# A change to a kernel

A Trainium2 kernel in raw Bass for eight cores. Each change is traced through the code before it is run; then its result is given, and at the end why.

## The inputs

From the reference program:

~~~python
D_MODEL = 1024
BATCH = 8
SEQ = 4096
DEPTH = 1
DA_HEADS = 4
DA_V_DIM = D_MODEL // (2 * DA_HEADS)
DA_HEAD_DIM = DA_V_DIM // 2
A_QK = DA_HEADS * 2 * DA_HEAD_DIM
A_V = DA_HEADS * DA_V_DIM
Q_BLOCK = 128
GLA_HEADS = 4
GLA_DV = D_MODEL // (2 * GLA_HEADS)
GLA_DK = GLA_DV // 2
B_QK = GLA_HEADS * GLA_DK
B_V = GLA_HEADS * GLA_DV
GLA_GATE_RANK = 16
GLA_TAU = 16.0
GLA_CHUNK = 64
RMS_EPS = 1e-6
SPLITS = (A_QK, A_QK, A_V, A_V,
          B_QK, B_QK, B_V, B_V, GLA_GATE_RANK,
          D_MODEL, D_MODEL)
D_IN = sum(SPLITS)
kernel_name = 'hybrid_diffattn_gla_gated_merge'
def setup_inputs(seed: int = 0) -> dict:
    key = jax.random.key(seed)
    ks = jax.random.split(key, 16)
    L = DEPTH
    nrm = jax.random.normal
    f32 = jnp.float32
    return {
        'x': nrm(ks[0], (BATCH, SEQ, D_MODEL), f32),
        'g_pre': 1.0 + 0.05 * nrm(ks[1], (L, D_MODEL), f32),
        'w_in': nrm(ks[2], (L, D_MODEL, D_IN), f32) * D_MODEL ** -0.5,
        'lam_q1': 0.1 * nrm(ks[3], (L, DA_HEAD_DIM), f32),
        'lam_k1': 0.1 * nrm(ks[4], (L, DA_HEAD_DIM), f32),
        'lam_q2': 0.1 * nrm(ks[5], (L, DA_HEAD_DIM), f32),
        'lam_k2': 0.1 * nrm(ks[6], (L, DA_HEAD_DIM), f32),
        'g_sub_a': 1.0 + 0.05 * nrm(ks[7], (L, DA_V_DIM), f32),
        'w_alpha': nrm(ks[8], (L, GLA_GATE_RANK, B_QK), f32) * GLA_GATE_RANK ** -0.5,
        'b_alpha': 0.1 * nrm(ks[9], (L, B_QK), f32),
        'g_sub_b': 1.0 + 0.05 * nrm(ks[10], (L, GLA_DV), f32),
        'w_up_a': nrm(ks[11], (L, A_V, D_MODEL), f32) * A_V ** -0.5,
        'w_up_b': nrm(ks[12], (L, B_V, D_MODEL), f32) * B_V ** -0.5,
        'w_out': nrm(ks[13], (L, D_MODEL, D_MODEL), f32) * D_MODEL ** -0.5,
        'g_post': 1.0 + 0.05 * nrm(ks[14], (L, D_MODEL), f32),
    }
~~~

## The kernel

This version passes the check below. Parts that the changes do not touch are left out, as marked.

~~~python
import math
from contextlib import ExitStack
import numpy as np
import ml_dtypes
import concourse.bass as bass
import concourse.mybir as mybir
from concourse.bass_utils import run_bass_kernel_spmd
F32 = mybir.dt.float32
BF16 = mybir.dt.bfloat16
AF = mybir.ActivationFunctionType
ALU = mybir.AluOpType
AX = mybir.AxisListType
S = 4096
D = 1024
T = 512
NT = S // T
DIN = 5648
# ... lines 18 to 20 left out
C_QA, C_KA, C_VA, C_ZA, C_QB, C_KB, C_VB, C_ZB, C_LR, C_GA, C_GB = 0, 512, 1024, 1536, 2048, 2304, 2560, 3072, 3584, 3600, 4624
NEG = -30000.0
# ... lines 23 to 25 left out
class _Op:
    __slots__ = ("eng", "fn", "deps", "is_dma", "sem", "val", "needs_inc", "seq", "know")
    def __init__(self, eng, fn, is_dma):
# ... lines 29 to 32 left out
        self.sem = None
# ... lines 34 to 37 left out
class _Prog:
# ... lines 39 to 44 left out
    def op(self, eng, fn, reads=(), writes=(), dma=None):
        o = _Op(eng, fn, dma is not None)
        deps = {}
        for k in reads:
            w = self.last_writer.get(k)
            if w is not None:
                deps[id(w)] = w
        for k in writes:
            w = self.last_writer.get(k)
            if w is not None:
                deps[id(w)] = w
            for r in self.readers.get(k, ()):
                deps[id(r)] = r
        o.deps = list(deps.values())
        for k in reads:
            self.readers.setdefault(k, []).append(o)
        for k in writes:
            self.last_writer[k] = o
            self.readers[k] = []
        if dma is not None:
            o.sem = dma
            if dma not in self.dma_slots:
                self.dma_slots.append(dma)
        o.seq = len(self.ops)
        self.ops.append(o)
        return o
    def emit(self, block_engines, sems):
# ... lines 72 to 80 left out
        for o in ops:
            if o.is_dma:
                slot = o.sem
                dcnt[slot] = dcnt.get(slot, 0) + 16
                o.sem = slot
                o.val = dcnt[slot]
            elif o.needs_inc:
                cnt[o.eng] += 1
                o.sem = o.eng
# ... lines 90 to 93 left out
        for o in ops:
            mine = held[o.eng]
            need = {}
            for d in o.deps:
                if (not d.is_dma) and d.eng == o.eng and o.eng not in same:
                    continue
                if d.val > need.get(d.sem, (0, None))[0]:
                    need[d.sem] = (d.val, d)
# ... lines 102 to 112 left out
        def make(eng_name):
            my_ops = [o for o in ops if o.eng == eng_name]
            def body(e):
                for o in my_ops:
# ... lines 117 to 121 left out
                    for s, v in on_ins:
                        if ins is None:
                            e.wait_ge(sems[s], v)
                        else:
                            ins.wait_op(sems[s], v, "sem-ge")
                    if o.needs_inc and ins is not None:
                        ins.then_inc(sems[o.sem], 16 if o.is_dma else 1)
            return body
        for eng_name, deco in block_engines.items():
            deco(make(eng_name))
def _build(ntiles=NT):
    nc = bass.Bass("TRN2", target_bir_lowering=False)
    def din(name, shape, dt=F32):
        return nc.dram_tensor(name, shape, dt, kind="ExternalInput").ap()
    x = din("x", [S, D])
    w_in = din("w_in", [D, DIN])
# ... lines 138 to 144 stand in the diff
    ident_d = din("ident", [128, 128], BF16)
    tri_d = din("tri", [128, 128], BF16)
    negm_d = din("negmask", [128, 128], BF16)
    ef_d = din("eftab", [128, 4])
    rmask_d = din("resetmask", [128, 512], BF16)
    out = nc.dram_tensor("out", [S, D], F32, kind="ExternalOutput").ap()
    wsc = nc.dram_tensor("wsc", [30, 128, PCOL], BF16).ap()
    P = _Prog()
    with ExitStack() as es:
        def SB(name, shape, dt):
            return es.enter_context(nc.sbuf_tensor("sb_" + name, shape, dt))
        def PSM(name, shape, dt):
            return es.enter_context(nc.psum_tensor("ps_" + name, shape, dt))
# ... lines 158 to 165 stand in the diff
        QT = [SB(f"QT{i}", [128, 4, T], BF16) for i in range(2)]
        yT = SB("yT", [128, 8, T], BF16)
        szB = yT[:, 0:4, :]
        khT = yT[:, 4:6, :]
# ... lines 170 to 172 left out
        gtB = SB("gtB", [128, 4, 128], BF16)
# ... lines 174 to 177 left out
        khat = SB("khat", [128, 4, 2, 128], BF16)
        scr = SB("scr", [128, 6, 512], F32)
        PT = [SB(f"PT{i}", [128, 2, 512], BF16) for i in range(2)]
        ztmp = SB("ztmp", [128, 512], F32)
# ... lines 182 to 188 stand in the diff
        ATs = SB("ATs", [128, 4, 128], BF16)
        ident = SB("ident", [128, 128], BF16)
        tri = SB("tri", [128, 128], BF16)
        negm = SB("negm", [128, 128], BF16)
        eft = SB("eft", [128, 4], F32)
        rmask = SB("rmask", [128, 512], BF16)
        gpost = SB("gpost", [128, D], F32)
        smalls = SB("smalls", [128, 12], F32)
# ... lines 197 to 205 left out
        ssb = SB("ssb", [128, 16], F32)
        rsb = SB("rsb", [128, 16], F32)
        rstdb = SB("rstdb", [128, 16], F32)
        ssz = SB("ssz", [128, 64], F32)
        rsz = SB("rsz", [128, 32], F32)
        rstdz = SB("rstdz", [128, 32], F32)
        rz = SB("rz", [128, 8], F32)
        gl = [scr[:, 0, :], scr[:, 1, :]]
        cum = [scr[:, 2, :], scr[:, 3, :]]
# ... lines 215 to 227 stand in the diff
        _build.sbuf_left = nc.sbuf_bytes_remaining
        block = es.enter_context(nc.Block())
        BANK = {"q0": psQ[0], "q1": psQ[1], "q2": psQ[2], "f0": psF[0], "f1": psF[1], "a0": poa[0], "a1": poa[1], "a2": poa[2]}
        idle_banks = ["f0", "f1", "q0", "q1", "q2"]
# ... lines 232 to 239 left out
        def bview(b):
            return BANK[b][:, :].bitcast(BF16).rearrange("p (k c) -> p k c", c=128)
        def mm(out_, lhsT, rhs, start, stop, reads, writes, **kw):
            P.op("pe", lambda e: e.matmul(out=out_, lhsT=lhsT, rhs=rhs, start=start, stop=stop, **kw), reads=reads, writes=writes)
        def dve(fn, reads, writes):
            P.op("dve", fn, reads=reads, writes=writes)
        def act(fn, reads, writes):
            P.op("act", fn, reads=reads, writes=writes)
        def pool(fn, reads, writes):
            P.op("pool", fn, reads=reads, writes=writes)
        def consts(eng, sem, items):
            for dst, src, key in items:
                P.op(eng, lambda e, dst=dst, src=src: e.dma_start(out=dst, in_=src), writes=[key], dma=sem)
# ... lines 253 to 259 stand in the diff
                xseq += [4 * t + s for s in range(4)]
        for t in range(1, ntiles):
            xseq += [4 * (t - 1) + s for s in range(4)]
# ... lines 263 to 269 stand in the diff
        def xbuf(i):
            return XPRO[i] if i < 7 else XBUF[(i - 7) % 3]
        x_owner = {}
        def x_load(done=None):
            if done is not None:
                del x_owner[done]
            while xst["loaded"] < len(xseq):
                i = xst["loaded"]
                ap, keys, sem = xbuf(i)
                if sem in x_owner or i >= xst["limit"]:
                    return
                x_owner[sem] = i
                xst["loaded"] += 1
                g = xseq[i]
                P.op("sp", lambda e, ap=ap, g=g: e.dma_start(out=ap, in_=x[g * 128:(g + 1) * 128, :]), writes=keys, dma=sem)
        def x_take(g):
            i = xst["used"]
            assert xseq[i] == g and i < xst["loaded"]
# ... lines 288 to 297 stand in the diff
        pool(lambda e: e.memset(stbf[:], 0.0), [], ["stbf"])
        pool(lambda e: e.memset(lamrow[:], 1.0), [], ["lamrow"])
        def setup_small():
            dve(lambda e: e.tensor_tensor(out=lamt[:, 0:64], in0=lamv_st[:, 0:64], in1=lamv_st[:, 64:128], op=ALU.mult), [], ["oaf"])
            dve(lambda e: e.tensor_tensor(out=lamt[:, 64:128], in0=lamv_st[:, 128:192], in1=lamv_st[:, 192:256], op=ALU.mult), [], ["oaf"])
            dve(lambda e: e.reduce_sum(out=lams[:, 0:2], in_=lamt.rearrange("p (a b) -> p a b", a=2), axis=AX.X), ["oaf"], ["lams01", "oaf"])
            act(lambda e: e.activation(out=lams[:, 2:4], in_=lams[:, 0:2], func=AF.Exp), ["lams01"], ["lams23"])
            dve(lambda e: e.tensor_tensor(out=lams[:, 4:5], in0=lams[:, 3:4], in1=lams[:, 2:3], op=ALU.subtract), ["lams23"], ["nlam"])
            dve(lambda e: e.tensor_scalar(out=lams[:, 4:5], in0=lams[:, 4:5], scalar1=-LAM_INIT, scalar2=None, op0=ALU.add),
                ["nlam"], ["nlam"])
            dve(lambda e: e.tensor_copy(out=lamrow[:].rearrange("p (a m) -> p a m", m=2)[:, :, 1],
# ... lines 309 to 317 stand in the diff
        stgK = [KT[:, i // 2, 2048 + (i % 2) * 1024:2048 + (i % 2 + 1) * 1024].bitcast(F32) for i in range(8)]
        sctr = [0]
        cctr = [0]
        def stage_load(src_ap, split):
# ... lines 322 to 326 left out
            P.op("sp", lambda e: e.dma_start(out=dst, in_=src_ap), writes=[f"stg{i}"], dma=f"stg{i}")
            return i
        def conv(dst_ap, src_ap, stg, key, scale_ap, scale_c):
            rd = [f"stg{stg}"] + (["smalls"] if scale_ap is not None else [])
# ... lines 331 to 345 left out
        for nm, col in (("QA", C_QA), ("KA", C_KA)):
            piece(nm + "0", "fm", col)
            piece(nm + "1", "fm", col + 256)
        for nm, col in (("VA", C_VA), ("ZA", C_ZA), ("VB", C_VB), ("ZB", C_ZB)):
# ... lines 350 to 359 left out
        def conv_piece(pid, slot):
# ... lines 361 to 365 left out
            if kind == "fm":
                col = args[0]
                for k2 in range(4):
                    i = stage_load(w_in[k2 * 256:(k2 + 1) * 256, col:col + 256].rearrange("(k p) c -> p k c", p=128), 2)
                    for k in range(2):
                        kc = 2 * k2 + k
                        convs.append((base[:, kc * 256:(kc + 1) * 256], stgK[i][:, k * 256:(k + 1) * 256], i, wk(k2),
                                      smalls[:, kc:kc + 1], 1.0))
            elif kind == "tm":
                col, half = args
                for k in range(4):
                    kc = 4 * half + k
# ... lines 378 to 385 left out
            else:
                for k in range(2):
                    kc = 2 * args[0] + k
                    for hh in range(2):
                        i = stage_load(w_out[kc * 128:(kc + 1) * 128, hh * 512:(hh + 1) * 512], 1)
                        convs.append((base[:, k * 1024 + hh * 512:k * 1024 + (hh + 1) * 512], stgK[i], i, wk(k * 2 + hh), None, 0.5))
            def finish():
                for c in convs:
                    conv(*c)
                P.op("pool", lambda e: e.dma_start(out=wsc[pid], in_=base), reads=[wk(n) for n in range(4)], writes=[f"wsc{pid}"],
                     dma=f"wst{slot}")
            return finish
        QKV = ["QA0", "QA1", "KA0", "KA1", "VA0", "VA1"]
        SEQ_Z = ["ZA0", "ZA1"]
# ... lines 400 to 406 stand in the diff
        wst = {"loaded": 0, "acq": 0, "seen": set()}
        pend = []
        def flush(keep):
            while len(pend) > keep:
                pend.pop(0)[1]()
        def emit_load():
            i = wst["loaded"]
            if i >= len(wseq):
                flush(0)
                return
            pid = PINDEX[wseq[i]]
            slot = i % NPIECE
            if pid not in wst["seen"]:
                wst["seen"].add(pid)
                flush(1)
                pend.append((i, conv_piece(pid, slot)))
            else:
                flush(max(len(pend) - 1, 0))
                P.op("sp", lambda e: e.dma_start(out=wring[:, slot, :], in_=wsc[pid]), reads=[f"wsc{pid}"],
                     writes=[f"w{slot}_{n}" for n in range(4)], dma=f"wld{slot}")
            wst["loaded"] += 1
        def acquire(name):
            i = wst["acq"]
            assert wseq[i] == name, (wseq[i], name)
            assert i < wst["loaded"], name
            while pend and pend[0][0] <= i:
                flush(len(pend) - 1)
            wst["acq"] += 1
            return i % NPIECE
        def release(n=1):
            for _ in range(n):
                emit_load()
        def chain(n, one, evict, cost=0.26):
            st = {}
            def part(lo, hi, last):
                def f():
                    if lo == 0:
                        st["b"] = bank_take()
                    for k in range(lo, hi):
                        one(st["b"], k, k == 0, k == n - 1)
                    if last:
                        evict(st["b"])
                        bank_give(st["b"])
                return f
            if n <= 4:
                return [(cost * n, part(0, n, True), False)]
            return [(cost * 4, part(0, 4, False), True), (cost * (n - 4), part(4, n, True), False)]
# ... lines 454 to 459 left out
        def before(units, fn):
            c, f0, mid = units[0]
            def f():
                fn()
                f0()
            return [(c, f, mid)] + units[1:]
        def hkeys(t):
            return [f"hT{t % 2}_{s}" for s in range(4)]
        def fm_chain(t, slot_of, jj, evict):
            h = hT[t % 2]
            def one(b, k, st_, sp_):
                sl = slot_of()
                mm(BANK[b][:, :], wring[:, sl, k * 256 + jj * 128:k * 256 + (jj + 1) * 128], h[:, k, :], st_, sp_,
                   [f"w{sl}_{k // 2}"] + hkeys(t), [b])
            return chain(8, one, evict)
        def fm_piece(ts, name, evict):
            st = {}
            units = []
# ... lines 478 to 484 left out
        def tm_chunk(ts, names, evict):
            units = []
            st = {}
            for t in ts:
                for s in range(4):
                    def one(b, k, st_, sp_, s=s, t=t):
                        sl = st["sl"][k // 4]
                        kk = k % 4
                        mm(BANK[b][:, :], hT[t % 2][:, k, s * 128:(s + 1) * 128], wring[:, sl, kk * 512:(kk + 1) * 512], st_, sp_,
                           [f"w{sl}_{kk}", f"hT{t % 2}_{s}"], [b])
                    units += chain(8, one, lambda b, s=s, t=t: evict(t, s, b))
            return then(before(units, lambda: st.update(sl=[acquire(n) for n in names])), lambda: release(2))
        def a_stat(t, s):
            g = 4 * t + s
            ap, keys, _ = a_buf[g] = x_take(g)
# ... lines 500 to 506 left out
        def a_norm(t, s):
            g = 4 * t + s
            ap, keys, sem = a_buf[g]
            dve(lambda e: e.tensor_scalar(out=hb[g % 2][:], in0=ap, scalar1=rstd[:, g:g + 1], scalar2=None, op0=ALU.mult),
                keys + [f"rstd{g}"], [f"hb{g % 2}"])
            x_load(sem)
        def a_tr(t, s):
# ... lines 514 to 516 left out
            for kc in range(8):
                P.op("pe", lambda e, kc=kc: e.transpose(out=v[:, kc, :], in_=hb[g % 2][:, kc * 128:(kc + 1) * 128], identity=ident[:]),
                     reads=[f"hb{g % 2}", "ident"], writes=[b])
# ... lines 520 to 524 left out
        def ev_q(t, j, b):
            dve(lambda e: e.tensor_scalar(out=QT[t % 2][:, j, :], in0=BANK[b][:, :], scalar1=0.125, scalar2=None, op0=ALU.mult),
                [b], [f"QT{t % 2}_{j}"])
        def ev_k(t, j, b):
            dve(lambda e: e.tensor_copy(out=KT[:, j, t * T:(t + 1) * T], in_=BANK[b][:, :]),
                [b], [f"KT{j}_{t}"] + ([f"stg{i}" for i in range(8)] if t == 4 else []))
        def ev_v(t, s, b):
            g = 4 * t + s
            dve(lambda e: e.tensor_tensor(out=V[:, g, :, 0:128], in0=BANK[b][:, :].rearrange("p (h c) -> p h c", c=128),
                                          in1=eft[:, :].unsqueeze(2).to_broadcast([128, 4, 128]), op=ALU.mult),
                [b, "eft"], [f"V{g}"])
        def u_qkv(t):
            return (fm_chunk(t, QKV[0:2], lambda j, b: ev_q(t, j, b)) + fm_chunk(t, QKV[2:4], lambda j, b: ev_k(t, j, b))
                    + tm_chunk([t], QKV[4:6], ev_v))
        def u_silu(t, names, dst, dkey):
            def ev(t_, s, b):
                act(lambda e: e.activation(out=ztmp[:], in_=BANK[b][:, :], func=AF.Tanh, scale=0.5), [b], ["ztmp"])
                dve(lambda e: e.scalar_tensor_tensor(out=dst[:, s, :], in0=ztmp[:], scalar=1.0, in1=BANK[b][:, :],
                                                     op0=ALU.add, op1=ALU.mult), [b, "ztmp"], dkey(s))
            return tm_chunk([t], names, ev)
        def u_za(t):
# ... lines 546 to 555 stand in the diff
                    mm(BANK[b][:, :], walpha[:, c * 128:(c + 1) * 128], lrT, True, True, ["walpha", "gtB"], [b])
                    act(lambda e: e.activation(out=gl[c], in_=BANK[b][:, :], func=AF.Exp, scale=-1.0, bias=nbal[:, c:c + 1]),
                        [b, "nbal"], [f"s{c}"])
                return f
            def soft():
                for c in range(2):
                    act(lambda e, c=c: e.activation(out=gl[c], in_=gl[c], func=AF.Ln, bias=1.0, scale=1.0), [f"s{c}"], [f"s{c}"])
                for c in range(2):
                    dve(lambda e, c=c: e.tensor_tensor_scan(out=cum[c], data0=rmask[:, :], data1=gl[c], initial=0.0,
                                                            op0=ALU.mult, op1=ALU.add), [f"s{c}", "rmask"], [f"s{2 + c}"])
            def decay():
                for c in range(2):
                    act(lambda e, c=c: e.activation(out=eb[c], in_=cum[c], func=AF.Exp, scale=-1.0 / 16.0), [f"s{2 + c}"], [f"s{4 + c}"])
                    act(lambda e, c=c: e.activation(out=cum[c], in_=cum[c], func=AF.Exp, scale=1.0 / 16.0), [f"s{2 + c}"], [f"s{2 + c}"])
                for c in range(2):
                    dve(lambda e, c=c: e.tensor_copy(out=eblast[:, c, :], in_=eb[c].rearrange("p (s j) -> p s j", j=128)[:, :, 127]),
# ... lines 572 to 596 left out
        def g_khat():
            b = falloc()
            v = bview(b)
            for s in range(4):
                for c in range(2):
                    P.op("pe", lambda e, s=s, c=c: e.transpose(out=v[:, c * 4 + s, :], in_=khT[:, c, s * 128:(s + 1) * 128],
                                                               identity=ident[:]), reads=[f"yT{4 + c}", "ident"], writes=[b])
            dve(lambda e: e.tensor_copy(out=khat[:].rearrange("p s c j -> p c s j"), in_=v.rearrange("p (c s) j -> p c s j", c=2)),
                [b], ["khat"])
        def g_at(s):
            b = falloc()
            for c in range(2):
                mm(BANK[b][:, c * 256:(c + 1) * 256], ktT[:, c, s * 128:(s + 1) * 128], qtT[:, c, :, s * 128:(s + 1) * 128], True, True,
                   [f"ktT{c}", f"qtT{c}"], [b])
            dve(lambda e: e.tensor_tensor(out=ATs[:], in0=BANK[b][:, :].rearrange("p (h q) -> p h q", h=4),
                                          in1=tri[:].unsqueeze(1).to_broadcast([128, 4, 128]), op=ALU.mult), [b, "tri"], ["ATs"])
        def g_o(s):
            b = falloc()
            for hd in range(4):
                c, hh = hd // 2, hd % 2
# ... lines 617 to 623 stand in the diff
                mm(BANK[b][:, c * 256:(c + 1) * 256], khat[:, s, c, :], vb[:, s, c * 256:(c + 1) * 256], True, True,
                   ["khat", f"vb{s}"], [b])
            for c in range(2):
                for hh in range(2):
                    r = slice(64 * hh, 64 * hh + 64)
                    dve(lambda e, c=c, hh=hh, r=r: e.scalar_tensor_tensor(
                        out=state[r, c, :], in0=state[r, c, :], scalar=eblast[r, c, s:s + 1],
                        in1=BANK[b][r, c * 256 + hh * 128:c * 256 + (hh + 1) * 128], op0=ALU.mult, op1=ALU.add),
# ... lines 632 to 656 stand in the diff
            for hd in range(4):
                P.op("pe", lambda e, hd=hd: e.transpose(out=v[:, hd, :], in_=gtB[:, hd, :], identity=ident[:]),
                     reads=["gtB", "ident"], writes=[b])
            dve(lambda e: e.tensor_copy(out=gbT[:, :, s * 128:(s + 1) * 128], in_=v[:, 0:4, :]), [b], [f"gbT{s}"])
        GB_KEYS = [f"gbT{s}" for s in range(4)]
        def u_e(t):
            units = []
            head = []
            ga = gaT[t % 2]
            ga_keys = [f"gaT{t % 2}_{h}" for h in range(4)]
            ta = [scr[:, 0, :], scr[:, 1, :]]
            tb = [scr[:, 2, :], scr[:, 3, :]]
            for p_ in range(4):
                st = {}
                gates = []
                for j in range(2):
                    for nm, dst, key in (("a", ta[j], f"s{j}"), ("b", tb[j], f"s{2 + j}")):
                        def ev(b, dst=dst, key=key):
                            act(lambda e: e.activation(out=dst, in_=BANK[b][:, :], func=AF.Tanh, scale=0.5), [b], [key])
# ... lines 676 to 680 left out
                if p_ == 0:
                    head = gates
                else:
                    units += gates
                for j in range(2):
                    jj = 2 * p_ + j
# ... lines 687 to 703 left out
                    if j == 0:
                        ua = before(ua, lambda st=st, p_=p_: (drain_posts(), st.update(u=acquire(f"U{p_}"))))
                    ub = chain(4, one_b, ev_b)
                    if j == 1:
                        ub = then(ub, release)
                    units += ua + ub
            return head, units
        posts = []
        def run_post():
            if posts:
                posts.pop(0)()
        def drain_posts():
            while posts:
                run_post()
        def u_f(t):
            units = []
            st = {}
            xr = {}
            def fin(s):
                g = 4 * t + s
# ... lines 724 to 734 stand in the diff
                for hh in range(2):
                    def one(b, k, st_, sp_, s=s, hh=hh):
                        sl = st["sl"][k // 2]
                        mm(BANK[b][:, :], yT[:, k, s * 128:(s + 1) * 128],
                           wring[:, sl, (k % 2) * 1024 + hh * 512:(k % 2) * 1024 + (hh + 1) * 512], st_, sp_,
                           [f"yT{k}", f"w{sl}_{(k % 2) * 2 + hh}"], [b])
                    def ev(b, s=s, hh=hh, g=g):
                        act(lambda e: e.activation(out=junk[:, :], in_=BANK[b][:, :], func=AF.Square,
# ... lines 743 to 749 stand in the diff
                    if hh == 0:
                        u = before(u, lambda s=s, g=g: xr.update({s: x_take(g)}))
                    else:
                        def stat(g=g):
                            dve(lambda e: e.tensor_tensor(out=rsz[:, g:g + 1], in0=ssz[:, 2 * g:2 * g + 1], in1=ssz[:, 2 * g + 1:2 * g + 2],
                                                          op=ALU.add), [f"ssz{g}_0", f"ssz{g}_1"], [f"rsz{g}"])
                            dve(lambda e: e.tensor_scalar(out=rsz[:, g:g + 1], in0=rsz[:, g:g + 1], scalar1=1.0 / D, scalar2=EPS,
                                                          op0=ALU.mult, op1=ALU.add), [f"rsz{g}"], [f"rsz{g}"])
                            pool(lambda e: e.tensor_tensor(out=rstdz[:, g:g + 1], in0=rsz[:, g:g + 1], in1=lams[:, 5:6], op=ALU.pow),
                                 [f"rsz{g}", "nhalf"], [f"rstdz{g}"])
                        u = then(u, stat)
                        if s == 3:
                            u = then(u, lambda: release(4))
                    if hh == 0 and s > 0:
                        u = then(u, lambda s=s: fin(s - 1))
                    units += u
            units.append((0.0, lambda: fin(3), False))
            return units
        def merge(main, side):
            res = []
            n, m = len(main), len(side)
# ... lines 771 to 778 stand in the diff
            return res + side[j:]
        def z(fn, *args):
            return (0.0, lambda: fn(*args), False)
        def w(c, fn, *args):
            return (c, lambda: fn(*args), False)
        def a_units(t):
            st = [z(a_stat, t, s) for s in range(4)]
            nm = [z(a_norm, t, s) for s in range(4)]
# ... lines 787 to 815 stand in the diff
            for kb in kbs:
                r = kb - 4 * t
                c0 = 0 if r < 0 else 128 * r
                rd = [f"KT{h}_{kb // 4}", f"QT{t % 2}_{h}"]
                for m in range(2):
                    b = bank_take()
                    todo.append((kb, r, c0, m, b))
                    mm(BANK[b][:, c0:512], KT[64 * m:64 * m + 64, h, kb * 128:(kb + 1) * 128],
                       QT[t % 2][64 * m:64 * m + 64, h, c0:512], True, True, rd, [b])
            for kb, r, c0, m, b in todo:
                if r >= 0:
                    mm(BANK[b][:, c0:c0 + 128], ident[:, :], negm[:, :], False, True, ["ident", "negm"], [b], skip_group_check=True)
            for kb, r, c0, m, b in todo:
                pp = kb % 2
                cbias = SLOPES[h] * (128.0 * r - 129.0)
                act(lambda e, pp=pp, m=m, c0=c0, b=b, cbias=cbias: e.activation(
                    out=PT[pp][:, m, c0:512], in_=BANK[b][:, c0:512], func=AF.Exp, bias=cbias, scale=1.0), [b], [f"PT{pp}_{m}"])
# ... lines 833 to 859 left out
        def post_head(t, h):
# ... lines 861 to 877 left out
            def p3(lo, hi):
                for a in range(lo, hi):
                    dve(lambda e, a=a: e.scalar_tensor_tensor(out=gtA[gi][:, a, :], in0=oaf[:, a, :],
                                                              scalar=rstda[:, h * 4 + a:h * 4 + a + 1],
                                                              in1=szA[:, a, h * 128:(h + 1) * 128], op0=ALU.mult, op1=ALU.mult),
                        ["oaf", f"rstda{h}", f"szA{a}"], [f"gtA{gi}"])
            def p4():
                b = falloc()
                v = bview(b)
                for a in range(4):
                    P.op("pe", lambda e, a=a: e.transpose(out=v[:, a, :], in_=gtA[gi][:, a, :], identity=ident[:]),
                         reads=[f"gtA{gi}", "ident"], writes=[b])
                dve(lambda e: e.tensor_copy(out=gaT[t % 2][:, h, :].rearrange("p (a q) -> p a q", a=4), in_=v[:, 0:4, :]),
                    [b], [f"gaT{t % 2}_{h}"])
            def none():
                pass
            posts.extend([p1, lambda: p2(0, 2), lambda: p2(2, 4), none, lambda: p3(0, 2), lambda: p3(2, 4), none, none, p4])
        def run_units(units):
            for _, f, _ in units:
# ... lines 897 to 911 stand in the diff
            total = sum(u[0] for u in units)
            nsteps = 4 * (4 * t + 4)
            done = [0.0]
            def pump(target):
                while units and done[0] + 0.5 * units[0][0] <= target:
# ... lines 917 to 931 stand in the diff
                    run_post()
                    i += 2
                    pump(total * i / nsteps)
                    prev = [(t, h, kb), (t, h, kb + 1)]
            run_units(units)
        emit_pv(*prev[0])
        emit_pv(*prev[1])
        head, body = u_e(ntiles - 1)
        tail = head[0:4] + [w(0.4, g_tr, 3)] + head[4:] + body + u_f(ntiles - 1)
# ... lines 941 to 947 stand in the diff
    bf = ml_dtypes.bfloat16
    k = np.arange(128)[:, None]
    q = np.arange(128)[None, :]
    tri = (q >= k).astype(np.float32)
    negm = np.where(k > q, NEG, 0.0).astype(np.float32)
    rmask = np.ones((128, 512), np.float32)
    rmask[:, ::128] = 0.0
    return {
        "ident": np.eye(128, dtype=np.float32).astype(bf),
        "tri": tri.astype(bf),
        "negmask": negm.astype(bf),
        "eftab": np.stack([np.exp(SLOPES[h] * (np.arange(128) - 127.0)) for h in range(4)], axis=1).astype(np.float32),
        "resetmask": rmask.astype(bf),
    }
_CACHE = {}
def kernel(x, g_pre, w_in, lam_q1, lam_k1, lam_q2, lam_k2, g_sub_a, w_alpha, b_alpha, g_sub_b, w_up_a, w_up_b, w_out, g_post):
    f = np.float32
    x = np.asarray(x, f)
# ... lines 966 to 968 left out
    smalls = np.zeros((128, 12), f)
    smalls[:, 0:8] = np.asarray(g_pre, f)[0].reshape(8, 128).T
    smalls[:, 8] = np.asarray(g_sub_a, f)[0]
# ... lines 972 to 983 stand in the diff
    }
    shared.update(_host_consts())
    cores = x.shape[0]
    in_maps = [dict(shared, x=np.ascontiguousarray(x[b])) for b in range(cores)]
    res = run_bass_kernel_spmd(nc, in_maps, core_ids=list(range(cores)))
    return np.stack([res.results[b]["out"] for b in range(cores)], axis=0).astype(np.float32)
~~~

## The check

Each version is built for the chip and then run in the instruction-level simulator with its race detector on. The run must end, and the outputs must be finite and agree with the reference within bounds. A version can fail by a data race, a semaphore race, a deadlock, NaN or inf, wrong values, a read of memory that it has not written, or a refusal by the build. The simulator fills memory that was never written with NaN and refuses most reads of bytes that still belong to an earlier tile. The race detector takes semaphore waits and drains, with what follows from them, as order. Queue order serves between TensorE's matmuls and transposes, except in the row-tile case below; on another engine it does not order a compute instruction's write after an earlier compute instruction's read, whatever the distance. It also counts as data races, when nothing orders them, two engines on one PSUM bank and 32-partition quadrant, reads included; two matmuls from different row tiles of one tiling mode into one bank and quadrant; and two Pool instructions in which different Q7 cores both read or both write the same 16 partitions, the cores being counted from each operand's start partition. A wait on an engine's compute instruction covers its earlier compute instructions. Most reads of SBUF or PSUM bytes last written under another tensor's name are refused, padding included.

## Change 1, to the kernel above

~~~diff
--- before.py
+++ after.py
@@ -138,7 +138,7 @@
     w_up_a = din("w_up_a", [512, D])
     w_up_b = din("w_up_b", [512, D])
     w_out = din("w_out", [D, D])
-    w_alpha = din("w_alpha", [16, 256])
+    w_alr = din("w_alr", [128, 512])
     smalls_d = din("smalls", [128, 12])
     lamv_d = din("lamv", [128, 256])
     gpost_d = din("gpost", [128, D])
@@ -158,8 +158,8 @@
         KT = SB("KT", [128, 4, S], BF16)
         V = SB("V", [128, 4 * ntiles, 4, 130], BF16)
         wring = SB("wring", [128, NPIECE, PCOL], BF16)
-        wlr = SB("wlr", [128, 8, 16], BF16)
-        walpha = SB("walpha", [16, 256], BF16)
+        wlr = SB("wlr", [128, 8, 32], BF16)
+        walpha = SB("walpha", [128, 256], BF16)
         xb = [SB(f"xb{i}", [128, 1024], F32) for i in range(3)]
         hb = [SB(f"hb{i}", [128, 1024], BF16) for i in range(2)]
         hT = [SB(f"hT{i}", [128, 8, T], BF16) for i in range(2)]
@@ -182,7 +182,7 @@
         oaf = SB("oaf", [128, 4, 128], F32)
         tmpo = SB("tmpo", [128, 8, 128], F32)
         junk = SB("junk", [128, 512], BF16)
-        lrT = gtB[0:16, :, :].rearrange("p a b -> p (a b)")
+        lrT = gtB[:].rearrange("p a b -> p (a b)")
         state = SB("state", [128, 2, 128], F32)
         stbf = SB("stbf", [128, 2, 128], BF16)
         eblast = SB("eblast", [128, 2, 4], F32)
@@ -215,13 +215,13 @@
         eb = [scr[:, 4, :], scr[:, 5, :]]
         lamv_st = oaf[:].rearrange("p a b -> p (a b)")[:, 0:256]
         lamt = oaf[:].rearrange("p a b -> p (a b)")[:, 256:384]
-        wlr_st = oaf[:, 3, :].rearrange("p (kc c) -> p kc c", kc=8)
-        walpha_st = ztmp[0:16, 0:256]
+        walpha_st = ztmp[:, 0:256]
+        wlr_st = ztmp[:, 256:512].rearrange("p (kc c) -> p kc c", kc=8)
         psQ = [PSM(f"q{i}", [128, 512], F32) for i in range(3)]
         psF = [PSM(f"f{i}", [128, 512], F32) for i in range(2)]
         poa = [PSM(f"oa{i}", [128, 512], F32) for i in range(3)]
         dma_names = (["stg%d" % i for i in range(8)] + ["wst%d" % i for i in range(NPIECE)] + ["wld%d" % i for i in range(NPIECE)]
-                     + ["cstA", "cstB"] + ["x%d" % i for i in range(7)] + ["st0", "st1", "st2"])
+                     + ["cstA", "cstB", "cstC"] + ["x%d" % i for i in range(7)] + ["st0", "st1"])
         sems = {}
         for nm in list(ENGS) + dma_names:
             sems[nm] = es.enter_context(nc.semaphore("s_" + nm))
@@ -253,7 +253,6 @@
             last = P.ops[-1]
             for _, _, key in items:
                 P.last_writer[key] = last
-        consts("sp", "cstA", [(ident[:], ident_d, "ident"), (smalls[:], smalls_d, "smalls")])
         xseq = []
         for t in (0, 1):
             if t < ntiles:
@@ -263,7 +262,7 @@
             if t + 1 < ntiles:
                 xseq += [4 * (t + 1) + s for s in range(4)]
         xseq += [4 * (ntiles - 1) + s for s in range(4)]
-        xst = {"loaded": 0, "used": 0, "limit": 4}
+        xst = {"loaded": 0, "used": 0, "limit": 1}
         XBUF = [(xb[i][:], [f"xb{i}", f"xc{i}"], f"x{i}") for i in range(3)]
         XPRO = XBUF + [(scr[:, 2 * i:2 * i + 2, :].rearrange("p a b -> p (a b)"), [f"s{2 * i}", f"s{2 * i + 1}"], f"x{3 + i}")
                        for i in range(3)] + [(tmpo[:].rearrange("p a b -> p (a b)"), ["tmpo0", "tmpo1", "tmpo2"], "x6")]
@@ -288,10 +287,9 @@
             xst["used"] += 1
             return xbuf(i)
         x_load()
-        consts("act", "cstB", [(wlr_st, w_in[:, C_LR:C_LR + 16].rearrange("(kc p) c -> p kc c", p=128), "oafw"),
-                               (walpha_st, w_alpha, "ztmp"), (lamv_st, lamv_d, "oaf"), (tri[:], tri_d, "tri"),
-                               (negm[:], negm_d, "negm"), (eft[:], ef_d, "eft"), (rmask[:], rmask_d, "rmask"),
-                               (gpost[:], gpost_d, "gpost")])
+        consts("sp", "cstA", [(ident[:], ident_d, "ident"), (smalls[:], smalls_d, "smalls")])
+        xst["limit"] = 4
+        x_load()
         pool(lambda e: e.memset(lams[:, 5:6], -0.5), [], ["nhalf"])
         pool(lambda e: e.memset(state[:], 0.0), [], ["state"])
         pool(lambda e: e.memset(qtT[:], 0.0), [], ["qtT0", "qtT1"])
@@ -309,9 +307,8 @@
                                         in_=lams[:, 4:5].to_broadcast([128, 4])), ["nlam"], ["lamrow"])
             dve(lambda e: e.tensor_scalar(out=nbal[:], in0=smalls[:, 10:12], scalar1=-1.0, scalar2=None, op0=ALU.mult), ["smalls"], ["nbal"])
             dve(lambda e: e.tensor_copy(out=walpha[:], in_=walpha_st), ["ztmp"], ["walpha"])
-            for kc in range(8):
-                dve(lambda e, kc=kc: e.tensor_scalar(out=wlr[:, kc, :], in0=wlr_st[:, kc, :], scalar1=smalls[:, kc:kc + 1],
-                                                     scalar2=None, op0=ALU.mult), ["oafw", "smalls"], ["wlr", "oaf"])
+            dve(lambda e: e.tensor_tensor(out=wlr[:], in0=wlr_st, in1=smalls[:, 0:8].unsqueeze(2).to_broadcast([128, 8, 32]),
+                                          op=ALU.mult), ["ztmp", "smalls"], ["wlr"])
             for hd in range(4):
                 dve(lambda e, hd=hd: e.tensor_copy(out=V[:, :, hd, 128], in_=eft[:, hd:hd + 1].to_broadcast([128, 4 * ntiles])),
                     ["eft"], ["Vz"])
@@ -400,7 +397,7 @@
         SEQ_E0 = ["GA0", "GB0"]
         SEQ_E = ["U0"] + [f"{n}{p_}" for p_ in range(1, 4) for n in ("GA", "GB", "U")] + [f"WO{i}" for i in range(4)]
         SEQ_G = ["VB0", "VB1", "ZB0", "ZB1", "QB0", "QB1"]
-        wseq = QKV + SEQ_Z + SEQ_G + (QKV if ntiles > 1 else [])
+        wseq = QKV + SEQ_Z + SEQ_G
         for t in range(1, ntiles):
             wseq = wseq + SEQ_E0 + SEQ_Z + SEQ_E + SEQ_G + (QKV if t + 1 < ntiles else [])
         wseq = wseq + SEQ_E0 + SEQ_E
@@ -546,10 +543,12 @@
             return u_silu(t, SEQ_Z, szA, lambda s: [f"szA{s}"])
         def u_glaproj(t):
             def lr_one(b, k, st_, sp_):
-                mm(BANK[b][0:16, :], wlr[:, k, :], hT[t % 2][:, k, :], st_, sp_, ["wlr"] + hkeys(t), [b])
+                g, half = k % 4, k // 4
+                mm(BANK[b][32 * g:32 * g + 32, :], wlr[:, 2 * g + half, :], hT[t % 2][:, 2 * g + half, :], half == 0, half == 1,
+                   ["wlr"] + hkeys(t), [b])
             def lr_ev(b):
-                dve(lambda e: e.tensor_copy(out=lrT, in_=BANK[b][0:16, :]), [b], ["gtB"])
-            u_lr = chain(8, lr_one, lr_ev)
+                dve(lambda e: e.tensor_copy(out=lrT, in_=BANK[b][:, :]), [b], ["gtB"])
+            u_lr = chain(8, lr_one, lr_ev, 0.08)
             def alpha(c):
                 def f():
                     b = falloc()
@@ -617,7 +616,7 @@
                 sl = slice(hd * 128, (hd + 1) * 128)
                 mm(BANK[b][:, sl], qtT[:, c, hh, s * 128:(s + 1) * 128], stbf[:, c, :], True, False, [f"qtT{c}", "stbf"], [b])
                 mm(BANK[b][:, sl], ATs[:, hd, :], vb[:, s, sl], False, True, ["ATs", f"vb{s}"], [b])
-            dve(lambda e: e.tensor_copy(out=gl[s % 2], in_=BANK[b][:, :]), [b], [f"s{s % 2}"])
+            dve(lambda e: e.tensor_copy(out=eb[s % 2], in_=BANK[b][:, :]), [b], [f"s{4 + s % 2}"])
         def g_s(s):
             b = falloc()
             for c in range(2):
@@ -632,25 +631,25 @@
                         [b, "eblast"], ["state"])
             pool(lambda e: e.tensor_copy(out=stbf[:], in_=state[:]), ["state"], ["stbf"])
         def g_ew(s):
-            o = gl[s % 2]
+            o = eb[s % 2]
             for hd in range(4):
                 i = s * 4 + hd
                 dve(lambda e, hd=hd, i=i: e.scalar_tensor_tensor(out=ATs[:, hd, :], in0=o[:, hd * 128:(hd + 1) * 128], scalar=1.0,
                                                                  in1=o[:, hd * 128:(hd + 1) * 128], op0=ALU.mult, op1=ALU.mult,
-                                                                 accum_out=ssb[:, i:i + 1]), [f"s{s % 2}"], ["ATs", f"ssb{s}"])
+                                                                 accum_out=ssb[:, i:i + 1]), [f"s{4 + s % 2}"], ["ATs", f"ssb{s}"])
             sl = slice(s * 4, (s + 1) * 4)
             dve(lambda e: e.tensor_scalar(out=rsb[:, sl], in0=ssb[:, sl], scalar1=1.0 / 128, scalar2=EPS, op0=ALU.mult, op1=ALU.add),
                 [f"ssb{s}"], [f"rsb{s}"])
             pool(lambda e: e.tensor_tensor(out=rstdb[:, sl], in0=rsb[:, sl], in1=lams[:, 5:6].to_broadcast([128, 4]), op=ALU.pow),
                  [f"rsb{s}", "nhalf"], [f"rstdb{s}"])
         def g_ew2(s):
-            o = gl[s % 2]
+            o = eb[s % 2]
             for hd in range(4):
                 i = s * 4 + hd
                 sl = slice(hd * 128, (hd + 1) * 128)
                 dve(lambda e, hd=hd, i=i, sl=sl: e.scalar_tensor_tensor(out=gtB[:, hd, :], in0=o[:, sl], scalar=rstdb[:, i:i + 1],
                                                                         in1=szB[:, s, sl], op0=ALU.mult, op1=ALU.mult),
-                    [f"s{s % 2}", f"rstdb{s}", f"yT{s}"], ["gtB"])
+                    [f"s{4 + s % 2}", f"rstdb{s}", f"yT{s}"], ["gtB"])
         def g_tr(s):
             b = falloc()
             v = bview(b)
@@ -724,11 +723,12 @@
                 ap, keys, sem = xr[s]
                 zg = [scr[:, 2 * (s % 2) + hh, :] for hh in range(2)]
                 for hh in range(2):
-                    dve(lambda e, hh=hh: e.scalar_tensor_tensor(out=ap[:, hh * 512:(hh + 1) * 512], in0=zg[hh],
-                                                                scalar=rstdz[:, g:g + 1], in1=ap[:, hh * 512:(hh + 1) * 512],
-                                                                op0=ALU.mult, op1=ALU.add),
-                        [f"s{2 * (s % 2) + hh}", f"rstdz{g}", keys[hh]], [keys[hh]])
-                P.op("pool", lambda e: e.dma_start(out=out[g * 128:(g + 1) * 128, :], in_=ap), reads=keys, dma="st" + sem[1:])
+                    dve(lambda e, hh=hh: e.scalar_tensor_tensor(out=zg[hh], in0=zg[hh], scalar=rstdz[:, g:g + 1],
+                                                                in1=ap[:, hh * 512:(hh + 1) * 512], op0=ALU.mult, op1=ALU.add),
+                        [f"s{2 * (s % 2) + hh}", f"rstdz{g}", keys[hh]], [f"s{2 * (s % 2) + hh}"])
+                P.op("pool", lambda e: e.dma_start(out=out[g * 128:(g + 1) * 128, :],
+                                                   in_=scr[:, 2 * (s % 2):2 * (s % 2) + 2, :].rearrange("p a b -> p (a b)")),
+                     reads=[f"s{2 * (s % 2)}", f"s{2 * (s % 2) + 1}"], dma=f"st{s % 2}")
                 x_load(sem)
             for s in range(4):
                 g = 4 * t + s
@@ -743,7 +743,7 @@
                                                    accum_out=ssz[:, 2 * g + hh:2 * g + hh + 1]), [b], ["junk", f"ssz{g}_{hh}"])
                         dve(lambda e: e.tensor_tensor(out=scr[:, 2 * (s % 2) + hh, :], in0=BANK[b][:, :],
                                                       in1=gpost[:, hh * 512:(hh + 1) * 512], op=ALU.mult),
-                            [b, "gpost", f"ssz{g}_{hh}"], [f"s{2 * (s % 2) + hh}"])
+                            [b, "gpost"], [f"s{2 * (s % 2) + hh}"])
                     u = chain(8, one, ev)
                     if s == 0 and hh == 0:
                         u = before(u, lambda: st.update(sl=[acquire(f"WO{i}") for i in range(4)]))
@@ -771,8 +771,6 @@
             j = 0
             for i, u in enumerate(main):
                 res.append(u)
-                if u[2]:
-                    continue
                 while j < m and (j + 1) * n <= (i + 1) * m:
                     res.append(side[j])
                     j += 1
@@ -787,29 +785,31 @@
             tr = [w(0.6, a_tr, t, s) for s in range(4)]
             none = (0.0, lambda: None, False)
             return [st[0], st[1], nm[0], nm[1], none, tr[0], st[2], tr[1], st[3], nm[2], nm[3], none, tr[2], tr[3]]
+        def core_units(k, gap):
+            none = (gap, lambda: None, False)
+            core = [w(0.6 * k, g_khat), none]
+            for s in range(4):
+                core += [w(0.3 * k, g_at, s)]
+                core += [z(g_ew2, s - 1)] if s >= 1 else [none]
+                core += [w(0.6 * k, g_o, s), w(0.3 * k, g_s, s), z(g_ew, s)]
+                if s >= 1:
+                    core += [w(0.4 * k, g_tr, s - 1)]
+            return core + [z(g_ew2, 3)]
         def stage_units(t):
             units = u_za(t)
             if t >= 1:
                 head, body = u_e(t - 1)
-                units = head[0:4] + [w(0.4, g_tr, 3)] + head[4:] + before(units, drain_posts) + body + u_f(t - 1)
+                units = merge(head + before(units, drain_posts), core_units(1.0, 0.0) + [z(lambda: None), w(0.4, g_tr, 3)]) + body + u_f(t - 1)
             u_lr, alpha, soft, decay, vbu, zbu, qku = u_glaproj(t)
             mid = [w(0.26, alpha(0)), w(0.26, alpha(1)), z(soft), z(decay)]
             gproj = u_lr + vbu[0:2] + mid[0:1] + vbu[2:4] + mid[1:3] + vbu[4:6] + mid[3:4] + vbu[6:] + zbu + qku
-            nxt = t + 1 < ntiles
-            if nxt and t >= 1:
+            if t >= 1 and t + 1 < ntiles:
                 gproj = merge(gproj, a_units(t + 1))
             units = units + gproj
-            k = 1.0 if nxt else 4.0
-            core = [w(0.6 * k, g_khat)]
-            for s in range(4):
-                core += [w(0.3 * k, g_at, s), w(0.6 * k, g_o, s), w(0.3 * k, g_s, s), z(g_ew, s)]
-                if s >= 1:
-                    core += [w(0.4 * k, g_tr, s - 1)]
-                core += [z(g_ew2, s)]
-            if nxt:
-                units = units + merge(u_qkv(t + 1), core)
-            else:
-                units = units + core
+            if t + 1 == ntiles:
+                units = units + core_units(3.0, 1.0)
+            elif t >= 1:
+                units = units + u_qkv(t + 1)
             return units
         def emit_qk(t, h, kbs):
             todo = []
@@ -897,15 +897,41 @@
                 f()
         emit_load()
         emit_load()
+        consts("sp", "cstB", [(ztmp[:], w_alr, "ztmp"), (lamv_st, lamv_d, "oaf"), (tri[:], tri_d, "tri"), (negm[:], negm_d, "negm"),
+                              (eft[:], ef_d, "eft"), (rmask[:], rmask_d, "rmask")])
         xst["limit"] = 8
         x_load()
         xst["limit"] = len(xseq)
         run_units(a_units(0))
+        pst = {}
+        def pro_fm(t, nm, ev):
+            res = []
+            for i in range(2):
+                for jj in range(2):
+                    res += fm_chain(t, lambda i=i: pst[f"{nm}{i}"], jj, lambda b, i=i, jj=jj: ev(t, 2 * i + jj, b))
+            return res
+        emit_load()
+        pst["QA0"] = acquire("QA0")
+        emit_load()
+        pst["QA1"] = acquire("QA1")
+        two = ntiles > 1
+        a1 = a_units(1) if two else []
+        run_units(merge(pro_fm(0, "QA", ev_q), a1[0:5]))
+        emit_load()
+        pst["KA0"] = acquire("KA0")
+        emit_load()
+        pst["KA1"] = acquire("KA1")
         setup_small()
-        for _ in range(4):
-            emit_load()
-        pro = u_qkv(0)
-        run_units(merge(pro, a_units(1)) if ntiles > 1 else pro)
+        run_units(merge(pro_fm(0, "KA", ev_k), a1[5:]))
+        emit_load()
+        if two:
+            run_units(pro_fm(1, "QA", ev_q))
+        release(2)
+        if two:
+            run_units(pro_fm(1, "KA", ev_k))
+        release(2)
+        consts("sp", "cstC", [(gpost[:], gpost_d, "gpost")])
+        run_units(tm_chunk([0, 1] if two else [0], QKV[4:6], ev_v))
         prev = []
         for t in range(ntiles):
             units = stage_units(t)
@@ -917,15 +943,15 @@
                     c, f, _ = units.pop(0)
                     f()
                     done[0] += c
+                    if c > 0:
+                        run_post()
             i = 0
             for h in range(4):
                 for kb in range(0, 4 * t + 4, 2):
                     if prev:
                         emit_pv(*prev[0])
                         run_post()
-                    run_post()
                     pump(total * (i + 0.8) / nsteps)
-                    run_post()
                     if prev:
                         emit_pv(*prev[1])
                     emit_qk(t, h, (kb, kb + 1))
@@ -941,7 +967,7 @@
         for _, f, _ in tail:
             f()
             run_post()
-        P.op("sp", lambda e: None, reads=[], writes=["xb0", "xc0", "xb1", "xc1", "xb2", "xc2"])
+        P.op("sp", lambda e: None, reads=[], writes=["s0", "s1", "s2", "s3"])
         P.emit({"pe": block.tensor, "act": block.scalar, "dve": block.vector, "pool": block.gpsimd, "sp": block.sync}, sems)
     return nc
 def _host_consts():
@@ -972,12 +998,16 @@
     smalls[:, 9] = np.asarray(g_sub_b, f)[0]
     smalls[:, 10:12] = np.asarray(b_alpha, f)[0].reshape(2, 128).T
     lamv = np.concatenate([np.asarray(v, f)[0] for v in (lam_q1, lam_k1, lam_q2, lam_k2)])[None, :].repeat(128, 0)
+    w_alr = np.zeros((128, 512), f)
+    for g in range(4):
+        w_alr[32 * g:32 * g + 16, 0:256] = np.asarray(w_alpha, f)[0]
+    w_alr[:, 256:512].reshape(128, 8, 32)[:, :, 0:16] = np.asarray(w_in, f)[0][:, C_LR:C_LR + 16].reshape(8, 128, 16).transpose(1, 0, 2)
     shared = {
         "w_in": np.ascontiguousarray(np.asarray(w_in, f)[0]),
         "w_up_a": np.ascontiguousarray(np.asarray(w_up_a, f)[0]),
         "w_up_b": np.ascontiguousarray(np.asarray(w_up_b, f)[0]),
         "w_out": np.ascontiguousarray(np.asarray(w_out, f)[0]),
-        "w_alpha": np.ascontiguousarray(np.asarray(w_alpha, f)[0]),
+        "w_alr": w_alr,
         "smalls": smalls,
         "lamv": np.ascontiguousarray(lamv),
         "gpost": np.ascontiguousarray(np.asarray(g_post, f)[0][None, :].repeat(128, 0)),
~~~

### Trace

1. Hunks in order.
- `w_alpha` becomes `w_alr` [128,512]; `wlr` [128,8,32], `walpha` [128,256], `lrT` all 128 partitions of `gtB`.
- `walpha_st` and `wlr_st` both sit in `ztmp`; semaphores gain `cstC` and lose `st2`.
- `cstA` moves behind the first x load; `cstB` moves to SP without `gpost`.
- `setup_small`: one `tensor_tensor` builds `wlr`.
- `wseq` drops the second QKV.
- `lr_one`: four column groups in one bank.
- `g_o`, `g_ew`, `g_ew2` use `eb` (keys s4, s5) in place of `gl`.
- `fin` writes `scr` and stores from it on `st{s % 2}`.
- `ev` in `u_f`: the DVE read list loses `ssz{g}_{hh}`.
- `merge` loses the `u[2]` skip; `core_units` and `stage_units` reorder the GLA core.
- New prologue; `run_post` moves into `pump`; the final wait is on s0 to s3; the host builds `w_alr`.

2. Low-rank chain. For k=0..3, g=k, half=0: `start=True` onto partitions 0, 32, 64, 96 with kc=0, 2, 4, 6. For k=4..7, half=1: accumulation with kc=1, 3, 5, 7. Does one group's start flag clear another's bits? The Trainium skill, "PSUM — Partial Sum Buffer", states that the cleared region is the bank times the quadrants written, and each group owns one quadrant with M=32. All operands start at partition 0 with K=128, so the row tile is the same for all eight; only the column tile differs, and it equals the output's start partition. All 128 partitions by 512 columns are written before `lr_ev` copies them into `lrT` (4×128 = 512 bf16).

3. Alpha matmul. `walpha[:, c*128:(c+1)*128]` contracts 128 partitions against `lrT`. The host puts `w_alpha` on rows 32g..32g+15 and zeros elsewhere; `wlr` columns 16..31 are zero, so those `lrT` rows are zero. The sum over g of the partial products equals the full contraction over eight kc, each partial rounded to bf16. The values hold up.

4. `ztmp` staging. `cstB` writes all of `ztmp` under key "ztmp"; both readers in `setup_small` list "ztmp". The `wlr` operands are [128,8,32] fp32 and a broadcast of `smalls[:, 0:8]`, both in SBUF from partition 0, which is legal. The first later write is the Tanh in `u_silu`, which writes key "ztmp" and so depends on both readers. The `lamt` ops list writes ["oaf"], whose last writer is the last `cstB` DMA (6×16 = 96). `eft` arrives with `cstB`, ahead of `ev_v`; `gpost` is loaded by `cstC` ahead of `u_f(0)`.

5. Weight ring in the prologue. `wseq` opens QA0, QA1, KA0, KA1, VA0, VA1, ZA0, ZA1, VB0, VB1, VB... The old prologue held 2+4 = 6 loads before the first acquire. The new one issues 2+2+2+1 = 7 loads (indices 0..6) before `pro_fm(1, "QA")`, which still reads QA0 in slot 0. Load 6 lands in slot `6 % NPIECE`. The value of `NPIECE` is left out. With 7 or more no slot is reused; with 6, `conv_piece` only stages and the write into the slot is deferred in `pend`: after load 6 `pend` holds indices 5 and 6, and the next `flush(1)` at load 7 finishes only index 5, with index 6 finished at load 8, inside the first `release(2)`, after the QA matmuls of tile 1. The second `release(2)` issues loads 9 and 10 after `pro_fm(1, "KA")`. No overwrite of a live piece follows for slots 0 to 3 from the printed lines; the six-slot case for loads 10 and VA0 cannot be settled with the constant unseen.

6. Acquire order. Stage 0 acquires SEQ_Z then SEQ_G and no QKV. Stage t≥1 acquires `head` (GA0, GB0), ZA, `body`, WO, SEQ_G, then QKV when t+1 < 8. This matches the new `wseq`. The x order is tiles 0 and 1, then f(t−1), a(t+1), and the prologue takes a(0), a(1) in that order.

7. GLA core moved into the next stage. `core_units` for tile t−1 is merged with `head` and `u_za(t)`. `head` writes s0..s3; the core now uses `eb` = s4, s5, so the two are disjoint. Is `eb` still needed? `decay` copied `eblast` out and `qku` of t−1 was emitted earlier; the write in `g_o` on key s4 or s5 depends on those readers. `szB` and `khT` live in `yT`, which `body` overwrites only after the merge. `merge` returns `res + side[j:]`, so `g_tr(3)` precedes `body`. The core order g_ew2(0), …, g_tr(0), g_ew2(1), …, g_tr(1) keeps `gtB` alternating between write and read. With the `u[2]` skip gone, `falloc` runs while a split chain holds a bank; `falloc` and `bank_take` are left out.

8. `fin` and the store. For s=0 the result goes to `scr` rows 0, 1 and is stored on `st0`; s=1 uses rows 2, 3 and `st1`; s=2 rewrites rows 0, 1 in `ev` with write keys s0, s1, which depend on the store registered as their reader. That write precedes the next `st0` DMA, so one DMA per semaphore is in flight and the counts 16, 32, … are unambiguous. `fin(s-1)` is emitted after chain (s, hh=0), which writes the other pair of rows. `x_load(sem)` writes xb/xc keys and depends on the two DVE reads. The final SP op on s0..s3 waits for the last two stores.

9. `ev` in `u_f`. For t=0, g=0, hh=0, after the eighth matmul into bank b, ScalarE runs `activation(... in_=BANK[b][:, :], func=AF.Square, accum_out=...)` with reads [b], and VectorE runs `tensor_tensor(... in0=BANK[b][:, :] ...)` with reads now `[b, "gpost"]` and writes s0. Both read all 128 partitions of one bank. What orders them? In `_Prog.op` a read depends only on `last_writer`; for key b that is the last matmul, since the ScalarE op enters `readers[b]` only. "gpost" points to the `cstC` DMA. The write key s0 points to its last writer and readers, all emitted before this Square. The removed key `ssz{g}_{hh}` was written by the Square and was the single edge from it to the VectorE op. An ACT wait inherited through s0 covers only ScalarE instructions up to that earlier one, never the later Square. No VectorE instruction sits between the two in emission, so nothing ahead on the DVE queue waits for this Square either; `stat`, which reads the ssz keys, comes after hh=1. Both ops are released by the same PE increment. The Trainium skill, "PSUM — Partial Sum Buffer", states that a ScalarE read and a VectorE read of one bank and quadrant together raise a collision and return wrong data, and the check counts such a pair as a data race. By contrast `u_silu` keeps its edge through "ztmp". The pair is unordered in each of the 64 evictions.

10. Remaining places. `run_post` inside `pump` changes emission order only, and `drain_posts` still precedes `u_za` and U0. SBUF grows by 256 bytes per partition for `wlr`; `walpha` reserves the same bytes. `st0`, `st1`, `cstC` all appear in `dma_names`.

11. Weighing. The unordered ScalarE and VectorE reads in step 9 follow from the printed dependency rule on every schedule, first in `u_f(0)` during stage 1. The ring depth of step 5 and the bank allocation of step 7 rest on unseen lines and show no fault in the printed ones. The version is forecast to build and then stop on a PSUM bank data race between the Square and the `gpost` multiply.

Verdict before the run: it fails with a data race (chance of passing: 4 in 100).

### Result

The version failed with a data race.

~~~text
PsumBankConflict: PSUM bank conflict (core 0): Activation READ(ps_f1) and the earlier DVE READ(ps_f1) both use PSUM bank 4, partitions 0-31, and nothing orders them: the earlier instruction is DVE instruction #375 and engine Activation is only synchronized with DVE instructions through #374.
Prior Instruction I-14892 : DVE TensorTensor wait:S[s_pe]>=1008 out=[dt.float32@sb_scr_set:[[3072, 128], [1, 512]]] in=[dt.float32@ps_f1_set:[[512, 128], [1, 512]], dt.float32@sb_gpost_set:[[1024, 128], [1, 512]]] op=AluOpType.mult  update:S[s_dve]++1
Current Instruction I-13011 : ACT Activation wait:S[s_pe]>=1008 out=[dt.bfloat16@sb_junk_set:[[512, 128], [1, 512]], dt.float32@sb_ssz_set:[[64, 128], [1, 1]]] in=[dt.float32@ps_f1_set:[[512, 128], [1, 512]], 0, 1, 0] func=ActivationFunctionType.Square  update:S[s_act]++1
~~~

## Trying a fix

Step 9 found this fault. The message pairs the Square (Activation READ of ps_f1, bank 4) with the `gpost` TensorTensor (DVE instruction #375): both wait only for s_pe at 1008, and Activation is synchronized with DVE only through #374. A repair can restore the edge through `ssz{g}_{hh}`.

~~~diff
--- before.py
+++ after.py
@@ -744,5 +744,5 @@
                         dve(lambda e: e.tensor_tensor(out=scr[:, 2 * (s % 2) + hh, :], in0=BANK[b][:, :],
                                                       in1=gpost[:, hh * 512:(hh + 1) * 512], op=ALU.mult),
-                            [b, "gpost"], [f"s{2 * (s % 2) + hh}"])
+                            [b, "gpost", f"ssz{g}_{hh}"], [f"s{2 * (s % 2) + hh}"])
                     u = chain(8, one, ev)
                     if s == 0 and hh == 0:
~~~

With `ssz{g}_{hh}` read again, the multiply waits for the Square that writes that key, so the two reads of one bank are ordered in all 64 evictions. No buffer or semaphore is added and no cycle arises, since the Square is emitted first. The remaining risk is a second fault hidden behind this one: the ring depth of step 5, the bank allocation of step 7 or the stores from `scr`. The printed lines show none. Chance of passing: 85 in 100.

The patched version passed the check.

The run confirms that the restored key removes the race, and that none of the risks named in the forecast makes the check fail; the patched version was not run on a chip. The patch cures the fault with a real wait. It gives up the change's overlap of Square and multiply, an overlap that one bank does not allow, and leaves the other hunks in place.

## Why change 1 failed

Two engines on one PSUM bank and quadrant need an order, reads included: that is the check's rule. The Trainium skill, "PSUM — Partial Sum Buffer", agrees that overlapping reads collide and mostly return wrong data, so on a chip the data would suffer whenever these two overlap (not run on a chip). Before the change, `ssz{g}_{hh}` in the multiply's read list protected the pair.

The trace in hindsight. Step 9 decided it, and the run of the patched version bears it out. Step 5 misquotes `wseq` after VB1: `SEQ_G` puts ZB0 there, not another VB piece, and nothing in the step rests on that entry.

Step 5 rested on the left-out `NPIECE`, and step 7 on the left-out `falloc` and `bank_take`; both said so. The patched version differs from the failing one only in the read list, so it keeps that prologue and the `merge` without the `u[2]` skip; both doubts close for the simulator check. The placement "first in `u_f(0)`" is likely, but the message does not name the tile or `g`.

To carry over. When a change drops a key from a dependency list that looks unused by the instruction, check whether it was the only edge between two engines reading one PSUM bank and quadrant, since this builder orders a read of a key only after that key's last writer and never after another reader of it.
